# A change to a kernel

A Trainium2 kernel in Tile. Each change is traced through the code before it is run; then its result is given, and at the end why.

## The inputs

From the reference program:

~~~python
D_MODEL = 1024
BATCH = 1
SEQ = 1024
DEPTH = 2
DEC_BATCH = 1
DEC_SEQ = 256
PAST_LEN = 128
GRID_W = 64
HEAD_DIM = 64
N_Q_HEADS = 8
N_KV_HEADS = 2
Q_PER_KV = N_Q_HEADS // N_KV_HEADS
Q_WIDTH = N_Q_HEADS * HEAD_DIM
KV_WIDTH = N_KV_HEADS * HEAD_DIM
SG_GROUPS = 8
SG_GROUP_DIM = 64
SG_WIDTH = SG_GROUPS * SG_GROUP_DIM
CHUNK = 128
Q_BLOCK = 128
D_FF = 2048
CONV_W = 3
ROPE_THETA = 10000.0
EPS = 1e-6
IN_WIDTH = Q_WIDTH + 2 * KV_WIDTH + 2 * SG_WIDTH + 2 * D_MODEL
kernel_name = "hybrid_gqa_gmlp_convffn_encoder"
_drawn_inputs = setup_inputs
def setup_inputs(seed: int = 0) -> dict:
    key = jax.random.key(seed)
    ks = jax.random.split(key, 20)
    f32 = jnp.float32
    def nrm(k, shape, fan_in):
        return jax.random.normal(k, shape, f32) * (fan_in ** -0.5)
    def gain(k, shape):
        return 1.0 + 0.02 * jax.random.normal(k, shape, f32)
    return {
        "x_prompt": jax.random.normal(ks[0], (BATCH, SEQ, D_MODEL), f32),
        "x_sample": jax.random.normal(ks[1], (DEC_BATCH, DEC_SEQ, D_MODEL), f32),
        "attn_norm_g": gain(ks[2], (DEPTH, D_MODEL)),
        "w_in": nrm(ks[3], (DEPTH, D_MODEL, IN_WIDTH), D_MODEL),
        "q_norm_g": gain(ks[4], (DEPTH, HEAD_DIM)),
        "k_norm_g": gain(ks[5], (DEPTH, HEAD_DIM)),
        "sg_norm_g": gain(ks[6], (DEPTH, SG_WIDTH)),
        "sg_w": nrm(ks[7], (DEPTH, SG_GROUPS, CHUNK, CHUNK), CHUNK),
        "sg_b": gain(ks[8], (DEPTH, SG_GROUPS, CHUNK)),
        "w_branch_a": nrm(ks[9], (DEPTH, Q_WIDTH, D_MODEL), Q_WIDTH),
        "w_branch_b": nrm(ks[10], (DEPTH, SG_WIDTH, D_MODEL), SG_WIDTH),
        "w_mix_out": nrm(ks[11], (DEPTH, D_MODEL, D_MODEL), D_MODEL),
        "ffn_norm_g": gain(ks[12], (DEPTH, D_MODEL)),
        "w_up": nrm(ks[13], (DEPTH, D_MODEL, 2 * D_FF), D_MODEL),
        "conv_w": nrm(ks[14], (DEPTH, CONV_W, 2 * D_FF), CONV_W),
        "conv_b": 0.02 * jax.random.normal(ks[15], (DEPTH, 2 * D_FF), f32),
        "w_down": nrm(ks[16], (DEPTH, D_FF, D_MODEL), D_FF),
        "final_norm_g": gain(ks[17], (D_MODEL,)),
    }
def setup_inputs(seed=0):
    import zlib
    import numpy as np
    out = dict(_drawn_inputs(seed))
    spreads = {}
    factors = {'attn_norm_g': 2.934,
     'q_norm_g': 8.0,
     'k_norm_g': 8.0,
     'sg_norm_g': 5.447,
     'sg_b': 5.84,
     'ffn_norm_g': 2.788,
     'conv_b': 2.707,
     'final_norm_g': 2.871}
    for name, (base, spread) in spreads.items():
        noise = np.random.default_rng([zlib.crc32(name.encode()), seed]).standard_normal(out[name].shape)
        drawn = base * np.exp(spread * noise) if base else spread * noise
        out[name] = __import__('jax').numpy.asarray(drawn.astype(out[name].dtype))
    for name, factor in factors.items():
        out[name] = (out[name] * factor).astype(out[name].dtype)
    return out
~~~

## The kernel

This version passes the check below. Parts that the changes do not touch are left out, as marked.

~~~python
import math
from contextlib import ExitStack
import numpy as np
import concourse.bass as bass
import concourse.tile as tile
from concourse import mybir
from concourse._compat import with_exitstack
from concourse.masks import make_identity
F32 = mybir.dt.float32
F32R = mybir.dt.float32r
AF = mybir.ActivationFunctionType
ALU = mybir.AluOpType
AX = mybir.AxisListType
P = 128
D = 1024
S_P, S_S = 1024, 256
NT = S_P + S_S
# ... lines 18 to 25 left out
GO = (0, 512, 1024)
GN = (512, 512, 256)
# ... lines 28 to 35 left out
class FM:
    def __init__(self, alloc, nk, dt, name):
        self.nk, self.dt, self.name, self.alloc = nk, dt, name, alloc
        self.slots = [None, None, None]
    def per(self, g):
        return min(self.nk, 2 if g < 2 else 4)
    def make(self, g):
        if self.slots[g] is None:
            per = self.per(g)
            self.slots[g] = [
                self.alloc([P, per, GN[g]], self.dt, f"{self.name}_{g}_{i}")
# ... lines 47 to 49 left out
    def slot(self, g, i):
        return self.slots[g][i]
# ... lines 52 to 65 left out
class SOp:
    def __init__(self, alloc, np, name):
        self.alloc, self.np, self.name = alloc, np, name
        self.a, self.b, self.c, self.d = ([None] * np for _ in range(4))
        self.s = None
    def pair(self, x, i):
        t = getattr(self, x)
        t[i] = [self.alloc([P, 2, 512], F32R, f"{self.name}{x}{j}{i}") for j in "hl"]
        return t[i]
    def b22(self, i):
        self.d[i] = self.alloc([P, 2, 512], F32R, f"{self.name}d{i}")
        return self.d[i]
    def sample(self):
        n = self.np // 2
        self.s = [[self.alloc([P, 4, 256], F32R, f"{self.name}s{j}{i}") for i in range(n)] for j in "hl"]
        return self.s
# ... lines 82 to 91 left out
def encoder_trunk(ctx, tc, xT, wts, sgw, sgb, cvec, qkg, rope, yT):
# ... lines 93 to 96 left out
    tpool = ctx.enter_context(tc.tile_pool(name="tpool", bufs=5))
# ... lines 98 to 100 left out
    def psum_layout(doubles):
        while psum:
            psum.pop().release()
        if doubles is None:
            return
        for n, bufs in (("p2", doubles), ("p1", 8 - 2 * doubles)):
            if bufs:
                psum.append(
# ... lines 109 to 114 left out
        return tpool.tile(shape, dt, name=name, tag="t")
    def two():
        return psum[0].tile([P, S_P], F32, name="two", tag="two")
# ... lines 118 to 138 left out
    class Weights:
# ... lines 140 to 146 left out
        def fetch(self, upto):
            while self.nst < min(upto, DEPTH * TILES_PER_LAYER):
                for _ in self.fetch_parts(1):
                    pass
        def fetch_parts(self, parts):
# ... lines 152 to 156 left out
            for j in range(parts):
                c = slice(j * n, (j + 1) * n)
                nc.sync.dma_start(out=t[:, c], in_=wts[i][:, c])
                yield
        def presum(self, eng=None):
# ... lines 162 to 165 left out
            eng = eng or nc.gpsimd
            ta, tb = self.st[r], self.st[r + 1]
            a11, a21, a12, a22 = ta[:, :512], ta[:, 512:], tb[:, :512], tb[:, 512:]
            eng.tensor_tensor(out=a22, in0=a21, in1=a22, op=ALU.add)
            eng.tensor_tensor(out=a21, in0=a11, in1=a21, op=ALU.subtract)
            eng.tensor_tensor(out=a11, in0=a22, in1=a11, op=ALU.subtract)
            eng.tensor_tensor(out=a12, in0=a12, in1=a11, op=ALU.subtract)
        def split(self, engs, parts=1):
            i = self.nsp
            kind, r = plan[i]
            src = r + (kind in "bd")
            self.fetch(src + 1)
            if kind == "c":
                self.presum()
            st = self.st[src]
            if kind in "pcd":
                self.st.pop(src)
# ... lines 183 to 187 left out
            for j in range(parts):
                c = slice(j * n, (j + 1) * n)
                nc.scalar.copy(out=hi[:, c], in_=st[:, c])
                engs[i % len(engs)].tensor_tensor(
                    out=lo[:, c], in0=st[:, c], in1=hi[:, c].bitcast(F32), op=ALU.subtract
# ... lines 193 to 195 left out
                yield
        def ensure(self, upto, engs=None):
            while self.nsp < min(upto, len(plan)):
                for _ in self.split(engs or (nc.gpsimd,)):
                    pass
        def __getitem__(self, i):
            return self.hl[i]
    W = Weights()
    both = (nc.vector, nc.gpsimd)
    def wk(i, j, n):
        hi, lo = W[i]
# ... lines 207 to 213 left out
    def split_lo(out, in_, hi, eng):
        eng.tensor_tensor(out=out, in0=in_, in1=hi.bitcast(F32), op=ALU.subtract)
    def rsqrt_small(dst, src, n):
        nc.gpsimd.tensor_tensor(out=dst, in0=src, in1=nhalf[:, :n], op=ALU.pow)
    deferred = []
    def pop_deferred():
        if deferred:
            deferred.pop(0)()
    def flush_deferred():
        while deferred:
            deferred.pop(0)()
    rstd_t = cpool.tile([P, 16], F32, name="rstd_t")
    class Norm:
# ... lines 227 to 230 left out
        def parts(self, g, k):
# ... lines 232 to 236 left out
            nc.vector.scalar_tensor_tensor(
                out=self.hlo.ch(g, k), in0=xs, scalar=gk, in1=hi.bitcast(F32),
                op0=ALU.mult, op1=ALU.subtract,
            )
        def squares(self, g, i, eng=None, later=False):
            n = GN[g]
            eng = eng or nc.gpsimd
            sq = talloc([P, 2, n], F32, f"sq{i}")
            if g < 2:
                src = self.x.slot(g, i)
            else:
                src = self.x.slot(2, i // 2)[:, 2 * (i % 2) : 2 * (i % 2) + 2, :]
            nc.scalar.activation(out=sq, in_=src, func=AF.Square)
            if i == 0:
                self.acc[g] = sq
            def add():
                acc = self.acc[g]
                if i > 0:
                    eng.tensor_tensor(out=acc, in0=acc, in1=sq, op=ALU.add)
                if i == 3:
                    eng.tensor_tensor(out=acc[:, 0], in0=acc[:, 0], in1=acc[:, 1], op=ALU.add)
# ... lines 258 to 260 left out
        def pair(self, g, i):
            if self.hhi is not None:
                self.parts(g, 2 * i)
                self.parts(g, 2 * i + 1)
            self.squares(g, i)
        def stat(self, g):
            n = GN[g]
            nt = n // P
            acc = self.acc.pop(g)
# ... lines 270 to 282 left out
        def spread(self, g):
# ... lines 284 to 287 left out
            nc.vector.tensor_tensor(
                out=r2[:, 1, :nt], in0=r, in1=r2[:, 0, :nt].bitcast(F32), op=ALU.subtract
# ... lines 290 to 296 left out
        def bcast(self, g):
            n = GN[g]
            ps = one()[:, :n]
            d = self.diag.pop(g)
# ... lines 301 to 308 left out
        def finish(self, g, y):
            n, per = GN[g], self.x.per(g)
            rb = self.rb[:, GO[g] : GO[g] + n]
            def step(k):
# ... lines 313 to 321 left out
                nc.sync.dma_start(
                    out=y[k * P : (k + 2) * P, GO[g] : GO[g] + n].rearrange("(c p) n -> p c n", p=P),
                    in_=self.x.slot(g, k // per)[:, o : o + 2],
# ... lines 325 to 336 left out
    def times(out, ps, in1):
        return [
            lambda: nc.vector.tensor_tensor(out=out[:, :S_P], in0=ps[0], in1=in1[:, :S_P], op=ALU.mult),
            lambda: nc.vector.tensor_tensor(
                out=out[:, S_P:], in0=ps[1][:, :S_S], in1=in1[:, S_P:], op=ALU.mult
            ),
        ]
    def run(fs):
        for f in fs:
            f()
    def token_rows(ps, t, wi, per, n):
        for k in range(8):
            token_k(ps, t, k, wi, per, n)
            yield k
# ... lines 351 to 355 left out
    def move_x(src, dst, xx, g, load, only=None):
        per = xx.per(g)
        for i in range(8 // per) if only is None else (only,):
            d = (src if load else dst)[i * per * P : (i + 1) * per * P, GO[g] : GO[g] + GN[g]].rearrange(
                "(c p) n -> p c n", p=P
            )
            if load:
                nc.sync.dma_start(out=xx.slot(g, i), in_=d)
            else:
                nc.sync.dma_start(out=d, in_=xx.slot(g, i))
# ... lines 366 to 370 left out
    first_tile = W.fetch_parts(2)
    for k in range(2):
# ... lines 373 to 375 left out
        next(first_tile)
    nc.sync.dma_start(out=cv[:, C_FFN:], in_=cvec[:, C_FFN:])
    for i in range(1, 4):
        move_x(xT, None, x, 0, True, only=i)
        W.fetch(min(i + 1, 3))
    first_split = W.split((nc.vector,), 2)
    for k in range(2):
        norm.parts(0, k)
        next(first_split)
    next(first_split, None)
    for i in range(1, 4):
        norm.parts(0, 2 * i)
        norm.parts(0, 2 * i + 1)
        W.ensure(i + 1, both)
# ... lines 390 to 393 left out
    for l in range(DEPTH):
# ... lines 395 to 406 left out
        W.ensure(wb0 + 4)
        vsn = [salloc([P, 2, 512], F32, f"vsn{t}") for t in range(NTILE // 2)]
        vps = {}
        def vs_mm(t, last=False):
            vps[t] = one()
            for k in token_rows(vps[t], t, wb0, 2, 512):
                if last and k % 2 == 1:
                    W.ensure(wb0 + 4 + k // 2 + 1, both)
        def vs_post(t):
            dst = vsn[t // 2][:, t % 2]
            nc.scalar.activation(
                out=dst, in_=vps.pop(t), func=AF.Gelu_apprx_tanh, scale=rstd_t[:, t : t + 1]
# ... lines 419 to 429 left out
        if l == 0:
# ... lines 431 to 437 left out
            for i in range(4):
                norm.pair(1, i)
# ... lines 440 to 450 left out
            for i in range(4):
                norm.pair(2, i)
# ... lines 453 to 491 left out
        def spatial(c, gu):
# ... lines 493 to 513 left out
            for g in range(3):
                hi = ushi.ch(g, c)
                src = gu[:, GO[g] : GO[g] + GN[g]]
                split_hi(hi, src)
                split_lo(uslo.ch(g, c), src, hi, nc.gpsimd)
        for c in range(4):
            wi = wb0 + 4 + c
            ps = feature_chunk(lambda k: wk(wi, k, P), hhi, hlo, 8)
            run(late)
            late = []
            W.ensure(wi + 4)
            gu = talloc([P, NT], F32, "gu")
            run(times(gu, ps, norm.rb))
# ... lines 527 to 530 left out
        for c in range(8):
# ... lines 532 to 534 left out
            if c % 2 == 0:
                W.ensure(gbi + 4)
            sg = talloc([P, NT], F32, "sgb")
            run(times(sg, ps, norm.rb))
            nc.scalar.activation(out=sg, in_=sg, func=AF.Sigmoid)
            ps = feature_chunk(lambda k: wk(wbi, (c % 2) * 4 + k, P), ushi, uslo, 4)
            if c % 2 == 1:
                W.ensure(gbi + 4)
            run(times(sg, ps, sg))
            d = dpool.tile([P, NT], F32, name=f"tbd{l}_{c}")
            nc.sync.dma_start(out=d, in_=sg)
            tb_d.append(d)
        ushi = uslo = None
        rA, rB = [], []
        for i in range(2):
# ... lines 550 to 558 left out
            rA.append(r[:, 0])
            rB.append(r[:, 1])
        base = wb0 + 20
        for c in range(8):
            ps = feature_chunk(lambda k: wk(base + c, k, P), hhi, hlo, 8)
            W.ensure(base + c + 4)
            sg = talloc([P, NT], F32, "sga")
            run(times(sg, ps, norm.rb))
            nc.scalar.activation(out=sg, in_=sg, func=AF.Sigmoid)
            d = dpool.tile([P, NT], F32, name=f"gad{l}_{c}")
            nc.sync.dma_start(out=d, in_=sg)
            ga_d.append(d)
        def rope1(src, nh, i, t, tmp):
            n = nh * HD
            pos = t if t < 8 else t - 8
            sq, t1 = tmp[:, 0:n], tmp[:, n : 2 * n]
            nc.scalar.activation(out=sq, in_=src, func=AF.Square, scale=rstd_t[:, t : t + 1])
            ss = smpool.tile([P, 8], F32, name="qss", tag="qss")
            r = smpool.tile([P, 8], F32, name="qr", tag="qr")
            t3 = t1.rearrange("p (h d) -> p h d", d=HD)
            rx = rstd_t[:, t : t + 1]
            nc.vector.tensor_tensor(
                out=t3, in0=src.rearrange("p (h d) -> p h d", d=HD),
# ... lines 582 to 593 left out
            s4 = src.rearrange("p (h f b d) -> p h f b d", f=2, b=2, d=16)
# ... lines 595 to 601 left out
            return (t1, sq), r[:, :nh]
        def rope2(ts, r, nh):
            t1, sq = ts
            nc.gpsimd.tensor_tensor(out=t1, in0=t1, in1=sq, op=ALU.add)
            t3 = t1.rearrange("p (h d) -> p h d", d=HD)
# ... lines 607 to 616 left out
        def first_queries(a, b):
            a.ps, b.ps = one(), one()
            for h in range(2):
                for job in (a, b):
                    for k in range(4 * h, 4 * h + 4):
                        token_k(job.ps, job.t, k, qi, 2, 512)
                    if h == 1 or job is b:
                        yield
        class QTile:
            def __init__(self, t):
                self.t = t
            def mm(self):
                self.ps = one()
                for _ in token_rows(self.ps, self.t, qi, 2, 512):
                    yield
# ... lines 632 to 636 left out
            def tr(self):
# ... lines 638 to 648 left out
                for j in range(2):
                    nc.vector.tensor_tensor(
                        out=q[halves[1 - j], :, j], in0=pst[halves[j]],
                        in1=q[halves[j], :, j].bitcast(F32), op=ALU.subtract,
                    )
                qT[self.t] = q.rearrange("p i j n -> p (i j) n")
        class KVTile:
            def __init__(self, t):
                self.t = t
            def mm(self):
                self.ps = one()
                for _ in token_rows(self.ps[:, :256], self.t, kvi, 4, 256):
                    pass
            def s1(self):
# ... lines 663 to 677 left out
                nc.vector.scalar_tensor_tensor(
                    out=dst[:, :, HD:P], in0=v3, scalar=rx, in1=dst[:, :, 0:HD].bitcast(F32),
                    op0=ALU.mult, op1=ALU.subtract,
# ... lines 681 to 683 left out
            def tr(self):
# ... lines 685 to 693 left out
                for h in range(2):
                    for j in range(2):
                        nc.vector.tensor_tensor(
                            out=k[h][j][halves[1 - j]], in0=pst[halves[h]],
                            in1=k[h][h][halves[h]].bitcast(F32), op=ALU.subtract,
                        )
        ohi, olo = FM(salloc, 4, F32R, "oh"), FM(salloc, 4, F32R, "ol")
        class Unit:
# ... lines 702 to 722 left out
            def expo(self, a):
# ... lines 724 to 729 left out
                s = smpool.tile([P, 1], F32, name="sm", tag="sm")
# ... lines 731 to 742 left out
            def transposes(self, a):
# ... lines 744 to 747 left out
                elif self.pT is None:
                    self.pT = []
                    for b in range(0, nb, 4):
                        n = min(4, nb)
                        self.pT.append(
                            [salloc([P, n, 256], F32R, "pTh"), salloc([P, n, 256], F32R, "pTl")]
                        )
                for b in range(0, nb, 4):
# ... lines 756 to 764 left out
                    nc.vector.tensor_tensor(
                        out=lo, in0=ps[:, :n], in1=hi.bitcast(F32), op=ALU.subtract
# ... lines 767 to 791 left out
            def out3(self):
# ... lines 793 to 798 left out
                nc.gpsimd.tensor_tensor(
                    out=olo.tok(self.t, self.hp), in0=ot[:, 1], in1=hi.bitcast(F32), op=ALU.subtract
# ... lines 801 to 830 left out
        W.ensure(qi + 2)
# ... lines 832 to 840 left out
        W.ensure(qi + 4, both)
        mm = first_queries(jobs[n], jobs[n + 1])
        next(mm)
        jobs[n - 2].tr()
        jobs[n - 1].s2()
        next(mm)
        jobs[n].s1()
        next(mm)
# ... lines 849 to 853 left out
        def do(c, i):
            nonlocal step
            if c == "m":
                if i not in mms:
                    mms[i] = jobs[i].mm()
                next(mms[i])
            elif c in "tu":
                jobs[i - 2].tr()
            elif c == "v":
                jobs[i - 1].tr()
            elif c in "23":
                jobs[i - 1].s2()
            elif c == "1":
                jobs[i].s1()
            elif i >= n + 3:
# ... lines 869 to 878 left out
        for n in range(step, nh):
            attention_step(n)
            if 24 <= n < 40:
                if n % 4 == 0:
                    prep = W.split((nc.gpsimd,), 4)
                next(prep)
# ... lines 885 to 905 left out
        def operand(n, name):
            out = []
            for g in range(2):
                out.append(FMR([salloc([P, 2, 512], F32R, f"{name}h{g}") for _ in range(n // 2)],
                               [salloc([P, 2, 512], F32R, f"{name}l{g}") for _ in range(n // 2)]))
            s2 = [salloc([P, 2, 2, 256], F32R, f"{name}2") for _ in range(n // 2)]
            out.append(FMR([a[:, 0] for a in s2], [a[:, 1] for a in s2]))
            return out
        def put(op, k, buf):
            for g in range(3):
                src = buf[:, GO[g] : GO[g] + GN[g]]
                split_hi(op[g].hi(k), src)
                split_lo(op[g].lo(k), src, op[g].hi(k), nc.gpsimd)
        def merge(c, tile_i, op, k, later, mid=None):
# ... lines 920 to 924 left out
            a, b = gates.pop(c)
# ... lines 926 to 929 left out
            fs = times(a, ps, a) + [
# ... lines 931 to 933 left out
            if later:
                deferred.extend(fs)
            else:
                run(fs)
# ... lines 938 to 946 left out
        def round_mid(op, tile_i, xx):
            wblock = lambda oc, k: wk(tile_i + oc // 4, (oc % 4) * 2 + k, P)
            for oc in range(8):
                for g in range(3):
                    accumulate(op, g, oc, wblock, xx)
                if oc % 4 == 3:
                    W.ensure(tile_i + oc // 4 + 4)
            flush_deferred()
        def round_last(op, tile_i, xx, nm, final=False, hook=None, order=None):
# ... lines 956 to 958 left out
            W.ensure(tile_i + n)
            order = order or ((0, 1, 2) if final else GORDER)
            eng = nc.vector if final else nc.gpsimd
            add = None
            for gi, g in enumerate(order):
                p = order[gi - 1] if gi else None
                for oc in range(8):
# ... lines 966 to 969 left out
                    if hook is not None:
                        hook(gi, g, oc)
                        continue
                    if final and gi and oc == 2:
                        nm.stat(p)
                        nm.spread(p)
                    if final and gi and oc == 3 + gi:
                        nm.bcast(p)
                        deferred.extend(nm.finish(p, yT))
                    if not final and gi == 1 and oc == 4:
                        nm.stat(p)
                    if oc % 2 == 1:
                        if nm.hhi is not None:
                            nm.parts(g, oc - 1)
                            nm.parts(g, oc)
                        if final:
                            add = nm.squares(g, oc // 2, eng, True)
                        elif gi > 0:
                            nm.squares(g, oc // 2, eng)
                    if not final and gi == 0 and oc == 7:
                        for i in range(4):
                            nm.squares(g, i, eng)
                    if not final and gi == 2 and oc == 1:
                        nm.spread(order[0])
                    if gi == 2 and oc % per == per - 1:
                        W.ensure(tile_i + 4 + oc // per + 1, (nc.vector,))
            if final:
                add()
                pop_deferred()
                nm.stat(2)
                flush_deferred()
                nm.spread(2)
                nm.bcast(2)
                run(nm.finish(2, yT))
            flush_deferred()
        load_gates(0)
        for g in range(3):
            x.make(g)
            move_x(xs_dram, None, x, g, True)
        wi = wb0 + 34
        m0 = operand(2, "m0")
        merge(0, wi, m0, 0, False, mid=last_pv)
        load_gates(1)
        units = heads = None
        merge(1, wi, m0, 1, False)
        W.ensure(wi + 4)
        m1 = operand(2, "m1")
        merge(2, wi + 1, m1, 0, False)
        merge(3, wi + 1, m1, 1, True)
        W.ensure(wi + 5)
        round_mid(m0, wi + 2, x)
        m0 = None
        m2 = operand(4, "m2")
        for c in range(4, 8):
            merge(c, wi + 4 + (c - 4) // 2, m2, c - 4, c == 7)
            if c % 2 == 1:
                W.ensure(wi + 8 + (c - 4) // 2)
        round_mid(m1, wi + 6, x)
        kG = vG = qT = m1 = None
        norm = Norm(x, C_FFN + 8 * l, None, None)
        hop = SOp(salloc, 4, "h")
        xs2 = dpool.tile([D, NT], F32, name="xmid")
        def hnorm(g, k):
            xk = x.ch(g, k)
            nc.vector.scalar_tensor_tensor(
                out=xk, in0=xk, scalar=cv[:, norm.gcol + k : norm.gcol + k + 1],
                in1=norm.rb[:, GO[g] : GO[g] + GN[g]], op0=ALU.mult, op1=ALU.mult,
            )
        def split2(t, src, eng):
            split_hi(t[0], src)
            split_lo(t[1], src, t[0], eng)
        def h_sample(i):
            for k in range(4 * i, 4 * i + 4):
                hnorm(2, k)
            if i == 0:
                hop.sample()
            split2((hop.s[0][i], hop.s[1][i]), x.slot(2, i), nc.gpsimd)
# ... lines 1047 to 1066 stand in the diff
            i = oc // 2
            if oc % 2 == 1 and not (g == 2 and oc % 4 == 1):
                move_x(None, xs2, x, g, False, only=i if g < 2 else oc // 4)
            if oc % 2 == 1:
                norm.squares(g, i, nc.gpsimd if gi == 2 and oc < 4 else nc.vector)
            if gi == 0:
                if oc % 2 == 1:
                    W.ensure(wi + 13 + i)
            elif gi == 1:
                if oc == 2:
                    norm.stat(1)
                elif oc == 3:
                    norm.spread(1)
                    W.presum()
                elif oc == 5:
                    norm.bcast(1)
                    W.ensure(wi + 17)
                elif oc > 5:
                    h_pair(1, oc - 6)
            else:
                if oc == 0:
                    norm.stat(2)
                    h_pair(1, 2)
                elif oc == 1:
                    norm.spread(2)
                    h_pair(1, 3)
                elif oc == 2:
                    norm.bcast(2)
                    h_sample(0)
                elif oc == 3:
                    h_sample(1)
                elif oc < 6:
                    for q in (2 * oc - 8, 2 * oc - 7):
                        b22(x.slot(1, q), q, hop, nc.gpsimd)
                    if oc == 5:
                        W.ensure(wi + 18)
        W.ahead = 4
        round_last(m2, wi + 8, x, norm, hook=h_hook, order=(1, 2, 0))
        wi += 12
        m2 = ohi = olo = None
        class Product:
            def __init__(self, v, b0, op):
                self.v, self.b0, self.op = v, b0, op
                self.x = self.y = self.z = self.s = None
            def w(self, what, i):
                t, half = LEFT[what]
                hi, lo = W[self.v[t]]
                o = half * 512 + (self.b0 + i) * P
                return hi[:, o : o + P], lo[:, o : o + P]
            def mm(self, out, left, right, more=False):
                for i in range(self.op.np):
                    whi, wlo = self.w(left, i)
                    bhi, blo = self.op.get(right, i)
                    mm3(out, whi, wlo, bhi, blo, not more and i == 0, i == self.op.np - 1, more)
            def first(self):
                self.x, self.y = one(), one()
                for i in range(self.op.np):
                    for out, left, right in ((self.x, "A11", "B11"), (self.y, "A12", "B21")):
                        mm3(out, *self.w(left, i), *self.op.get(right, i), i == 0, i == self.op.np - 1)
            def direct_steps(self):
                self.s = one()
                n = 2 * self.op.np
                for m, ws in enumerate((("A11", "A12"), ("A21", "A22"))):
                    out = self.s[:, 256 * m : 256 * m + 256]
                    for k in range(n):
                        mm3(out, *self.w(ws[k % 2], k // 2), *self.op.smp(k), k == 0, k == n - 1)
                        if k % (n // 2) == n // 2 - 1:
                            yield
            def direct(self):
                for _ in self.direct_steps():
                    pass
            def p6(self):
                self.mm(self.x, "S2", "T2", True)
            def p5(self):
                self.z = one()
                self.mm(self.z, "S1", "T1")
            def p7(self):
                self.mm(self.x, "S3", "T3", True)
            def p4(self):
                self.mm(self.y, "A22", "T4")
            def p3(self):
                self.mm(self.z, "S4", "B22", True)
        final = l == DEPTH - 1
        actd = dpool.tile([DFF, NT], F32, name="actd")
        class Up:
            def __init__(self, j, v):
                self.j, self.p = j, Product(v, 0, hop)
                self.raw = [None, None]
                self.raw_s = None
                self.dst = [None, None]
                self.tap = [None, None]
            def alloc_raw(self, m):
                if self.raw[m] is None:
                    if self.j == 0:
                        t = talloc([P, NT], F32, "raw")
                        self.raw[m] = t[:, :S_P]
                    else:
                        self.raw[m] = salloc([P, S_P], F32, "raw")
                return self.raw[m]
            def part(self, m, half):
                return self.alloc_raw(m)[:, 512 * half : 512 * half + 512]
            def snap(self, m, half):
                nc.scalar.copy(out=self.part(m, half), in_=self.p.x)
            def add(self, m, half, ps, src=None):
                o = self.part(m, half)
                nc.vector.tensor_tensor(out=o, in0=o if src is None else src, in1=ps, op=ALU.add)
            def sample(self):
                if self.raw_s is None:
                    self.raw_s = salloc([P, 2, S_S], F32, "raw_s")
                nc.scalar.copy(out=self.raw_s, in_=self.p.s.rearrange("p (m n) -> p m n", n=S_S))
            def c22(self):
                self.snap(1, 0)
                self.add(1, 1, self.p.z, self.part(1, 0))
            def c21(self):
                self.add(1, 0, self.p.y)
            def c12(self):
                self.add(0, 1, self.p.z)
            def conv(self, m):
                c = self.j + 16 * m
                c0 = C_CW + l * 96 + c
                w0, w1, w2 = (cv[:, c0 + 32 * i : c0 + 32 * i + 1] for i in range(3))
                bias = cv[:, C_CB + l * 32 + c : C_CB + l * 32 + c + 1]
                d = self.dst[m] = talloc([P, NT], F32, "conv")
                r, rs = self.raw[m], self.raw_s[:, m]
                nc.scalar.activation(out=d[:, :S_P], in_=r, func=AF.Identity, scale=w1, bias=bias)
                nc.scalar.activation(out=d[:, S_P:], in_=rs, func=AF.Identity, scale=w1, bias=bias)
                self.tap[m] = (w0, w2)
            def taps(self, m):
                d, r, rs = self.dst[m], self.raw[m], self.raw_s[:, m]
                for src, o, n in ((r, 0, S_P), (rs, S_P, S_S)):
                    for shift, w in ((-1, self.tap[m][0]), (1, self.tap[m][1])):
                        a, b = (1, n) if shift < 0 else (0, n - 1)
                        nc.vector.scalar_tensor_tensor(
                            out=d[:, o + a : o + b], in0=src[:, a + shift : b + shift], scalar=w,
                            in1=d[:, o + a : o + b], op0=ALU.mult, op1=ALU.add,
                        )
                self.raw[m] = None
            def gelu(self):
                nc.scalar.activation(out=self.dst[0], in_=self.dst[0], func=AF.Gelu_apprx_tanh)
            def act(self):
                g, v = self.dst
                nc.vector.tensor_tensor(out=v, in0=v, in1=g, op=ALU.mult)
                nc.sync.dma_start(out=actd[self.j * P : (self.j + 1) * P], in_=v)
                self.dst = self.raw_s = None
        class Round:
            def __init__(self, r, alloc):
                self.r, self.alloc = r, alloc
                self.op = SOp(salloc, 2, f"a{r}")
            def load(self):
                rows = slice(4 * self.r * P, (4 * self.r + 4) * P)
                self.e = [self.alloc([P, 2, 512], F32, "ae") for _ in range(2)]
                self.o = [self.alloc([P, 2, 512], F32, "ao") for _ in range(2)]
                self.sm = salloc([P, 4, S_S], F32, "as")
                for i in range(2):
                    for t, o in ((self.e[i], 0), (self.o[i], 512)):
# ... lines 1222 to 1254 stand in the diff
                def step(h, i):
                    t = [salloc([P, 2, 512], F32R, f"{n}{j}{h}{i}") for j in "hl"]
# ... lines 1257 to 1263 stand in the diff
        psum_layout(0)
        def group_tiles(j):
            return [v0 + i for i in ((0, 1, 4, 5), (2, 3, 6, 7))[j]] if j < 2 else [v0 + 4 * j + i for i in range(4)]
        ups = [Up(j, group_tiles(j)) for j in range(2)]
        d0, d1 = (u.p.direct_steps() for u in ups)
        next(d0)
        next(d0)
        norm.stat(0)
        next(d0)
        next(d0)
        norm.spread(0)
        next(d1)
        norm.bcast(0)
        for _ in d1:
            pass
        los = []
        for i in range(4):
            h_pair(0, i)
            run(los)
            los = split_both(hop.pair("a", i), x.slot(0, i))
        run(los)
        for u in ups:
            u.p.first()
        los = []
        for i in range(4):
# ... lines 1289 to 1299 stand in the diff
                split_hi(h[:, j], e[:, j])
                split_lo(lo[:, j], e[:, j], h[:, j], eng)
        for u in ups:
            u.sample()
        ups[1].snap(0, 0)
        W.presum(nc.vector)
        W.ensure(v0 + 7)
        x = None
        for u in ups:
            u.add(0, 0, u.p.y)
        prev = None
        rounds = [Round(r, salloc if r == 0 else talloc) for r in range(4)]
        for j in range(16):
            v = v0 + 4 * j
            if j < 2:
                u = ups[j]
            else:
                u = Up(j, group_tiles(j))
                u.p.first()
                u.p.direct()
# ... lines 1320 to 1325 stand in the diff
                if j > 1:
                    u.snap(0, 0)
                    W.ensure(v + 4)
                prev.taps(0)
                prev.gelu()
                if j > 1:
                    u.add(0, 0, u.p.y)
                prev.taps(1)
                prev.act()
                if j > 1:
                    u.sample()
# ... lines 1337 to 1351 stand in the diff
            u.p.p3()
            u.c12()
            prev = u
        x = FM(salloc, 8, F32, "xd")
# ... lines 1356 to 1376 stand in the diff
            rd = rounds[r]
            nx = rounds[r + 1]
            for q in range(2):
                ps = [Product(range(wi, wi + 4), 2 * m, rd.op) for m in range(2)]
                for m, p in enumerate(ps):
                    k = 4 * q + 2 * m
                    p.first()
                    p.direct()
                    add_x(0, k, p.x)
                    add_x(0, k, p.y)
                    add_x(2, k, p.s[:, :256])
# ... lines 1388 to 1421 stand in the diff
            norm = Norm(x, C_ATT + 8 * (l + 1), hhi, hlo)
        else:
            hhi = hlo = None
            norm = Norm(x, C_FIN, None, None)
        rounds = rd = nx = None
        round_last(last, wi, x, norm, final)
        psum_layout(None if final else 2)
        last = None
def _pack_weights(w_in, wa, wb, wm, wu, wd):
    w_in = w_in.reshape(8, P, -1)
    out = []
    def cols(w, c0, n, ks):
        return w[ks, :, c0 : c0 + n].transpose(1, 0, 2).reshape(P, -1)
    def kblock(w, c0):
        return cols(w, c0, P, slice(0, 8))
    for i in range(4):
        out.append(cols(w_in, CVS, 512, slice(2 * i, 2 * i + 2)))
    for c in range(4):
        out.append(kblock(w_in, CU + c * P))
    def branch(w, c):
        w4 = w.reshape(4, P, D)
        return np.concatenate([cols(w4, (c + j) * P, P, slice(0, 4)) for j in range(2)], axis=1)
    for c in range(0, 8, 2):
        out.append(kblock(w_in, CGB + c * P))
        out.append(branch(wb, c))
        out.append(kblock(w_in, CGB + (c + 1) * P))
    for c in range(8):
        out.append(kblock(w_in, CGA + c * P))
    for i in range(2):
        out.append(cols(w_in, CK, 256, slice(4 * i, 4 * i + 4)))
    for i in range(4):
        out.append(cols(w_in, CQ, 512, slice(2 * i, 2 * i + 2)))
    def rnd(w, r):
        wr = w.reshape(-1, P, D)[2 * r : 2 * r + 2]
        a = wr.reshape(2, P, 8, P).transpose(1, 2, 0, 3)
        return [a[:, :4].reshape(P, 1024), a[:, 4:].reshape(P, 1024)]
    out.append(branch(wa, 0))
    out.append(branch(wa, 2))
    out.extend(rnd(wm, 0))
    out.append(branch(wa, 4))
    out.append(branch(wa, 6))
    out.extend(rnd(wm, 1))
    def last4(w):
        w = w.transpose(1, 2, 0, 3)
        return [w[:, 2 * i : 2 * i + 2].reshape(P, 1024) for i in range(4)]
    out.extend(last4(wm.reshape(8, P, 8, P)[4:]))
    def group(w, ks, ms):
        for par in range(2):
            blocks = [
                w[k[par], :, m[j] * P : (m[j] + 1) * P] for j in range(2) for m in ms for k in ks
            ]
            out.append(np.concatenate(blocks, axis=1))
    wu = wu.reshape(8, P, -1)
    for j in range(16):
        group(wu, [(2 * i, 2 * i + 1) for i in range(4)], [(j, 16 + j)])
    wd3 = wd.reshape(16, P, D)
    for r in range(3):
        for q in range(2):
            ks = [(4 * r + 2 * i, 4 * r + 2 * i + 1) for i in range(2)]
            group(wd3, ks, [(4 * q + 2 * m, 4 * q + 2 * m + 1) for m in range(2)])
    out.extend(last4(wd.reshape(16, P, 8, P)[12:]))
    return np.stack(out)
def _rope_tables():
    half = HD // 2
    t = np.arange(S_P)
    freq = np.float32(10000.0) ** (-np.arange(0, half, 2).astype(np.float32) / np.float32(half))
    freq = freq.astype(np.float32)
    ar = (t // GRID_W).astype(np.float32)[:, None] * freq[None, :]
    ac = (t % GRID_W).astype(np.float32)[:, None] * freq[None, :]
    cos = np.concatenate([np.cos(ar), np.cos(ar), np.cos(ac), np.cos(ac)], axis=1)
    sin = np.concatenate([-np.sin(ar), np.sin(ar), -np.sin(ac), np.sin(ac)], axis=1)
    tab = np.stack([cos, sin]).astype(np.float32).reshape(2, 8, P, HD)
    return np.ascontiguousarray(tab.transpose(2, 0, 1, 3))
def _layout(i):
    f = {k: np.asarray(v) for k, v in i.items()}
    a = {}
    a["xT"] = np.ascontiguousarray(np.concatenate([f["x_prompt"][0], f["x_sample"][0]], axis=0).T)
# ... lines 1499 to 1528 left out
def kernel(**inputs):
# ... lines 1530 to 1537 left out
    for name in _INS:
        arr = lay[name]
        arrays[f"in_{name}_dram"] = arr
        args.append(
            nc.dram_tensor(f"in_{name}_dram", arr.shape, mybir.dt.from_np(arr.dtype), kind="ExternalInput").ap()
        )
    args.append(nc.dram_tensor("out_0_dram", (D, NT), F32, kind="ExternalOutput").ap())
# ... lines 1545 to 1548 left out
    return (
        np.ascontiguousarray(y[:S_P])[None],
        np.ascontiguousarray(y[S_P:])[None],
    )
~~~

## The check

Each version is built for the chip and then run in the instruction-level simulator with its race detector on. The run must end, and the outputs must be finite and agree with the reference within bounds. A version can fail by a data race, a semaphore race, a deadlock, NaN or inf, wrong values, a read of memory that it has not written, or a refusal by the build. The simulator fills memory that was never written with NaN and refuses most reads of bytes that still belong to an earlier tile. Tile gives a tile its slot at its first write; tiles of one tag take their slots in the order in which the code first writes them, while other ready work may be reordered; a deadlock over slots is found when the kernel is built.

## Change 1, to the kernel above

~~~diff
--- before.py
+++ after.py
@@ -1047,20 +1047,24 @@
         def h_pair(g, i):
             for k in (2 * i, 2 * i + 1):
                 hnorm(g, k)
-        def split_both(t, src):
+        def split_both(t, src, dve=0):
             split_hi(t[0], src)
             return [
                 lambda j=j, e=e: split_lo(t[1][:, j], src[:, j], t[0][:, j], e)
-                for j, e in ((0, nc.vector), (1, nc.gpsimd))
+                for j, e in ((dve, nc.vector), (1 - dve, nc.gpsimd))
             ]
         def b22(o, i, op, eng):
             d = op.b22(i)
             split_hi(d[:, 0], o[:, 1])
             split_lo(d[:, 1], o[:, 1], d[:, 0], eng)
-        def sums_first(e, o, eng):
-            eng.tensor_tensor(out=e[:, 0], in0=o[:, 0], in1=e[:, 0], op=ALU.subtract)
-            eng.tensor_tensor(out=o[:, 0], in0=o[:, 1], in1=o[:, 0], op=ALU.subtract)
-            eng.tensor_tensor(out=o[:, 1], in0=o[:, 1], in1=e[:, 0], op=ALU.subtract)
+        def sums_first(e, o, eng, steps=False):
+            todo = [
+                lambda out=out, a=a, b=b: eng.tensor_tensor(out=out, in0=a, in1=b, op=ALU.subtract)
+                for out, a, b in (
+                    (e[:, 0], o[:, 0], e[:, 0]), (o[:, 0], o[:, 1], o[:, 0]), (o[:, 1], o[:, 1], e[:, 0])
+                )
+            ]
+            return todo if steps else run(todo)
         def sum_t4(e, o, eng):
             eng.tensor_tensor(out=e[:, 1], in0=e[:, 1], in1=o[:, 1], op=ALU.subtract)
         def h_hook(gi, g, oc):
@@ -1222,33 +1226,27 @@
                         rr = slice((4 * self.r + 2 * i) * P, (4 * self.r + 2 * i + 2) * P)
                         nc.sync.dma_start(out=t, in_=actd[rr, o : o + 512].rearrange("(c p) n -> p c n", p=P))
                 nc.sync.dma_start(out=self.sm, in_=actd[rows, S_P:].rearrange("(c p) n -> p c n", p=P))
-            def sample(self):
+            def sample(self, eng):
                 s = self.op.sample()
-                split2((s[0][0], s[1][0]), self.sm, nc.gpsimd)
+                split2((s[0][0], s[1][0]), self.sm, eng)
                 self.sm = None
-            def pairs(self, x, src):
+            def pairs(self, x):
                 los = []
                 for i in range(2):
-                    los += split_both(self.op.pair(x, i), src[i])
+                    los += split_both(self.op.pair(x, i), (self.o if x == "c" else self.e)[i], 1 if x == "c" else 0)
                 run(los)
+            def early(self):
+                self.pairs("a")
+                self.sample(nc.vector)
+                for i in range(2):
+                    b22(self.o[i], i, self.op, nc.vector)
             def sums(self):
+                out = []
                 for i in range(2):
-                    b22(self.o[i], i, self.op, nc.gpsimd)
-                for i in range(2):
-                    sums_first(self.e[i], self.o[i], nc.vector)
-                    sum_t4(self.e[i], self.o[i], nc.vector)
-            def early(self):
-                self.pairs("a", self.e)
-                self.sample()
-            def b(self):
-                self.pairs("b", self.e)
-            def c(self):
-                self.pairs("c", self.o)
-            def steps(self, direct):
-                if direct:
-                    return [self.load] + [None] * 5 + self.direct_steps()
-                return [self.load, None, lambda: self.pairs("a", self.e), self.sample, self.sums] + [None] * 8 + [
-                    self.b, self.c]
+                    e, o = self.e[i], self.o[i]
+                    out += sums_first(e, o, nc.vector, True)
+                    out.append(lambda e=e, o=o: sum_t4(e, o, nc.vector))
+                return out
             def direct_steps(self):
                 n = f"a{self.r}"
                 g = [[[None] * 2, [None] * 2] for _ in range(2)]
@@ -1257,7 +1255,7 @@
                     g[h][0][i], g[h][1][i] = t
                     run(split_both(t, (self.e, self.o)[h][i]))
                 def smp():
-                    self.sample()
+                    self.sample(nc.gpsimd)
                     self.plain = [FMR(*g[0]), FMR(*g[1]), FMR(self.op.s[0], self.op.s[1], 4)]
                 return [smp] + [lambda h=h, i=i: step(h, i) for h in range(2) for i in range(2)]
         v0 = wi
@@ -1289,11 +1287,14 @@
             sums_first(x.slot(0, i), x.slot(1, i), nc.vector)
             sum_t4(x.slot(0, i), x.slot(1, i), nc.gpsimd)
             run(los)
-            los = split_both(hop.pair("c", i), x.slot(1, i))[::-1]
-            if i == 2:
+            los = split_both(hop.pair("c", i), x.slot(1, i), 1)
+            if i == 1:
                 ups[0].snap(0, 0)
         run(los)
+        ups[0].p.p6()
         for i in range(4):
+            if i == 2:
+                ups[0].snap(0, 1)
             e = x.slot(0, i)
             h, lo = hop.pair("b", i)
             for j, eng in ((0, nc.vector), (1, nc.gpsimd)):
@@ -1320,6 +1321,9 @@
             if j == 1:
                 u.p.p6()
                 u.snap(0, 1)
+                u.p.p5()
+                u.p.p7()
+                u.c22()
             if j > 0:
                 prev.conv(0)
                 prev.conv(1)
@@ -1337,15 +1341,16 @@
                 W.ensure(v + 5)
             if j == 15:
                 rounds[0].load()
-            if j != 1:
+            if j > 1:
                 u.p.p6()
                 u.snap(0, 1)
-            u.p.p5()
-            u.p.p7()
-            u.c22()
+            if j != 1:
+                u.p.p5()
+                u.p.p7()
+                u.c22()
+            W.ensure(v + (8 if j == 0 else 6))
             if j == 15:
                 rounds[0].early()
-            W.ensure(v + (8 if j == 0 else 6))
             W.presum()
             u.p.p4()
             u.c21()
@@ -1356,21 +1361,19 @@
         for g in (0, 2, 1):
             x.make(g)
             move_x(xs2, None, x, g, True)
-        rounds[0].sums()
-        rounds[0].c()
-        rounds[0].b()
+        run(rounds[0].sums())
+        rounds[0].pairs("c")
+        rounds[0].pairs("b")
         hop = None
         def add_x(g, k, ps):
             dst = x.ch(g, k)
             nc.vector.tensor_tensor(out=dst, in0=dst, in1=ps, op=ALU.add)
         wi = v0 + 64
         last = None
-        todo = [
-            lambda: (prev.conv(0), prev.conv(1)), lambda: prev.taps(0), prev.gelu, lambda: prev.taps(1), prev.act,
-        ]
-        def pop_todo():
-            if todo:
-                f = todo.pop(0)
+        todo = []
+        def pop(fs):
+            if fs:
+                f = fs.pop(0)
                 if f is not None:
                     f()
         for r in range(3):
@@ -1388,34 +1391,47 @@
                     add_x(2, k + 1, p.s[:, 256:])
                     if m == 0:
                         W.ensure(wi + 4)
-                        if r or q:
-                            pop_todo()
+                    if r == 0 and q == 1:
+                        prev.conv(m)
+                        prev.taps(m)
+                        (prev.act if m else prev.gelu)()
                 W.ensure(wi + 5)
                 if q == 0:
-                    todo += nx.steps(r == 2)
+                    if r < 2:
+                        nx.load()
+                        todo += [None, None, lambda: nx.pairs("a"), None, lambda: nx.sample(nc.gpsimd), None,
+                                 lambda: b22(nx.o[0], 0, nx.op, nc.vector), lambda: b22(nx.o[1], 1, nx.op, nc.vector)]
+                elif r < 2:
+                    todo += nx.sums()
+                else:
+                    nx.load()
+                    todo += [None] * 4 + nx.direct_steps()
                 for m, p in enumerate(ps):
                     k = 4 * q + 2 * m
                     p.p6()
                     add_x(1, k, p.x)
-                    pop_todo()
+                    pop(todo)
                     p.p5()
                     p.p7()
                     add_x(1, k + 1, p.x)
                     add_x(1, k + 1, p.z)
-                    pop_todo()
+                    pop(todo)
                     if m == 1:
                         W.ensure(wi + 6)
                         W.presum()
                     p.p4()
                     add_x(0, k + 1, p.x)
                     add_x(0, k + 1, p.y)
-                    pop_todo()
+                    pop(todo)
                     p.p3()
                     add_x(1, k, p.z)
-                    pop_todo()
+                    pop(todo)
                 wi += 4
             while todo:
-                pop_todo()
+                pop(todo)
+            if r < 2:
+                nx.pairs("c")
+                nx.pairs("b")
         last = nx.plain
         if not final:
             hhi, hlo = FM(salloc, 8, F32R, "hhn"), FM(salloc, 8, F32R, "hln")
~~~

### Trace

1. Hunks in diff order.
- `split_both` gains `dve`, choosing which half goes to the vector engine. `sums_first` can return its steps.
- `Round`: `sample` takes an engine; `pairs` picks its own source; `early` also makes `b22`; `sums` returns a list; `steps` is removed.
- `direct_steps` passes `nc.gpsimd` to `sample`.
- Layer prologue: `split_both(..., 1)` for `c`, `snap(0, 0)` at `i == 1`, and `ups[0].p.p6()` and `snap(0, 1)` before the `j` loop.
- `j` loop: for `j == 1`, `p5/p7/c22` move ahead of `prev.conv`. At 15, `early` follows `W.ensure`.
- Down rounds: block 15's convolution moves to `r == 0, q == 1`; the load moves to the start of the second half of `q == 0` (or of `q == 1` for `r == 2`); pairs c and b run after the round.

2. Are the new lambdas bound correctly? `lambda out=out, a=a, b=b` freezes the views, and `eng` is the argument of one call. `return todo if steps else run(todo)` runs them at once for the prologue call. `lambda e=e, o=o: sum_t4(...)` is frozen too. `dve` 0 gives halves 0 and 1 to vector and GpSimd, and 1 gives the reverse. Each half is written once either way.

3. Do the in-place sums still follow the reads of the raw values? With e = (B11, B21) and o = (B12, B22), the order is e0 = o0-e0, o0 = o1-o0, o1 = o1-e0, e1 = e1-o1. For round 0, `early` reads e through `pairs("a")` and o[:,1] through `b22` before `run(rounds[0].sums())`. For rounds 1 and 2 the `q == 0` list holds pairs a, sample, b22, b22. It has eight entries, and `q == 0` makes 2 x 4 = 8 pops, so it is empty before `todo += nx.sums()`. The sums add 4 x 2 = 8 entries and `q == 1` pops eight. `nx.pairs("c")` reads o and `nx.pairs("b")` reads e after that. The values match.

4. Early `p6` for `ups[0]`: who has written its operands? T2 is the c pair of all four indices; the last lows are issued by `run(los)` just before `p6`. The left operand S2 is the presummed first tile, from `a11 = a22 - a11` in `presum`. By `group_tiles(0)` = v0+0, 1, 4, 5 it should be tile v0+4; the table `LEFT` is not printed. In `h_hook`, `wi` is 12 below v0, so `W.ensure(wi + 17)` splits through v0+4 and `W.ensure(wi + 18)` through v0+5. Both precede the prologue, so the operand exists.

5. Does `p6` destroy a value still wanted? `self.mm(self.x, "S2", "T2", True)` accumulates on x. `snap(0, 0)` copies A11·B11 at `i == 1`, before `p6` in code order, and Tile orders that read against the write. `snap(0, 1)` at `i == 2` copies the sum before `p7`, which is issued only in the `j = 0` trip. `add(0, 0, u.p.y)` precedes `p4`. For j = 0, `if j > 1` skips a second `p6`, and `if j != 1` still issues p5, p7 and c22 once.

6. The j = 1 trip: p6, snap, p5, p7, c22, then `prev.conv`. S1 should lie in the fourth tile, v0+7. `W.ensure(v + (8 if j == 0 else 6))` in trip j = 0 splits through v0+7, so it is ready. PSUM tag: even if block 0 still held x, y, z, s and block 1 x, y, s, the new z would be the eighth of eight buffers. `raw[1]` of block 1 is now allocated beside block 0's `raw_s`: raw0, raw1, raw_s, raw_s, four tiles. Trip j = 2 already holds raw0 of block 2 with raw0, raw1 and raw_s of block 1, also four.

7. Trip j = 15: `early` asks for four a tiles, two sample tiles and two d tiles, where it used to take six. The a (8), s (4) and c (8) tiles of `hop` have had their last readers by `p7`, ahead of it in code. The bound on `salloc` is not printed, but the growth is two tiles with twenty released.

8. Tag "t" in the down rounds: does it run out? `tpool` has five buffers. `rounds[1]` uses `talloc`, and `nx.load()` at `r = 0, q = 0` takes four for ae and ao. At `q = 1, m = 0`, `prev.conv(0)` takes the fifth. At m = 1, `prev.conv(1)` wants a sixth. Its companion `dst[0]` lives until `act`, which needs `dst[1]`. So the slot must come from ae or ao, whose last readers are sums, pairs c and pairs b, later in the code. Formerly the two conv tiles came before the load and `act` freed them first.

9. Is that a closed cycle? Sums depend on pairs a and b22, which are done in `q == 0`. Pairs c and b write `salloc` tiles, and no earlier `salloc` tile in the printed order awaits `conv(1)`. The products p6 to p3 and `add_x` need PSUM and weights, not `dst[1]`. No "t" tile stands between `conv(1)` and pairs b; the next are those of `rounds[2].load()`, after it. So sums and pairs may be scheduled while `conv(1)` is held, since other ready work may be reordered; that frees ae and ao, and then `conv(1)`, `taps(1)` and `act` go on. The dependency graph has no cycle, though this relies on later work overtaking a held instruction.

10. Can the overtaking work be starved of `salloc` space? It needs eight tiles for c and b of round 1. Block 15's `raw[1]` and `raw_s` stay held, two more than before. Ten of round 0's sixteen operand tiles drain as p6 to p3 run, and its e, o and all of `hop` are already dead. Formerly c and b were written before round 0's products ended, so the demand is not plainly larger. The pool's total is left out.

11. Does `rounds[3]` read a written row 15? `act` is issued at r = 0, and `nx.load()` for round 3 at r = 2, q = 1. Tile tracks the DRAM tile `actd`, which meets the Trainium skill's DMA page: a dependent DMA must wait for the earlier one's completion. The nine direct steps after four `None` are finished by `while todo`, before `last = nx.plain`.

12. Engine legality: the added vector work reads and writes SBUF, and the PSUM reads stay on the scalar and vector engines, so GpSimd touches no PSUM, as the Trainium skill's PSUM page requires. Same-bank access of x by the matmuls and the snaps is serialized by Tile.

13. Weighing: arithmetic, operand order and weight readiness close. The riskiest new access is the first write of `dst[1]` in `prev.conv(1)` with five "t" buffers held. It closes only because sums and the `nx.pairs("c")`, `nx.pairs("b")` calls do not depend on it. A slot deadlock at build is the one serious alternative; the forecast leans to a pass.

Verdict before the run: it passes the check (chance of passing: 60 in 100).

### Result

The version deadlocked.

~~~text
DeadlockException: Deadlock detected!
Tile conv_11768 (needed by I-11769, InstActivation from kernel.py::1195) is waiting for a slot of tag 't' of pool 'tpool' (bufs=5); all of that tag's slots are held by ae_11550, ae_11551, ao_11552, ao_11553, conv_11717.
If the tiles on a line above must be live at the same time, raise bufs= for their tag or give some of them another tag.
  line 1561, in kernel: with _tile.TileContext(nc) as tc:
~~~

## Trying a fix

Step 8 found it: `ae_11550` to `ao_11553` are round 1's four loads and `conv_11717` is block 15's first convolution, so `conv_11768` wants a sixth of five slots. The `q == 1` condition is at fault. Finishing block 15 at `q == 0`, before `nx.load()`, frees both convolution tiles first.

~~~diff
--- before.py
+++ after.py
@@ -1392,5 +1392,5 @@
                     if m == 0:
                         W.ensure(wi + 4)
-                    if r == 0 and q == 1:
+                    if r == 0 and q == 0:
                         prev.conv(m)
                         prev.taps(m)
~~~

Block 15 now holds two "t" tiles while round 0's sources sit in `salloc`, and `act` precedes `nx.load()` in code, so its release needs nothing later. The four loads then fit. Rounds 2 and 3 load after the preceding round's c and b pairs. Both raw tiles and `raw_s` also die earlier. The remaining risk is a hidden `salloc` shortage from the wider early work, since that bound is left out; a pass is likely. Chance of passing: 85 in 100.

The patched version passed the check.

The run confirms that with block 15 finished at `q == 0`, no slot deadlock remains and no second fault shows in the check; the patched version was not run on a chip. The patch cures the fault. It gives up the change's placing of block 15's convolutions beside the first products of the `q == 1` half. Keeping them there and moving round 1's `nx.load()`, with the `todo` entries that read its tiles, behind `prev.act` is another place to mend, untested.

## Why change 1 failed

The deciding rule, from the code's order and the deadlock message: where only work later in the code releases the slot that a first write needs, that work must be able to finish while the first write is held. Here the build found that it was not. The loaded tiles still had readers in `nx.sums()`, `nx.pairs("c")` and `nx.pairs("b")`, all later than the waiting convolution. The message does not say what held those readers back.

Before the change, the `todo` list of round 0 put `prev.act` ahead of `nx.steps`, whose first entry is `self.load`. The convolution tiles were therefore released by work that stood before the loads.

On a chip. The build stops while the instructions are being ordered, so no program exists and nothing reaches a chip.

The trace in hindsight. Step 8 counted the holders and the sixth request correctly. Step 9 then closed it wrongly with "sums and pairs may be scheduled while `conv(1)` is held, since other ready work may be reordered". That "may" was taken as a guarantee that later work would drain the slots. Its "The dependency graph has no cycle" left out the order in which each engine issues its work under `tc.manual_schedule()`, so it could not support that conclusion. Step 13 repeats the conclusion.

Step 9 also claimed that "no earlier `salloc` tile in the printed order awaits `conv(1)`". Block 15's `raw[1]` and `raw_s` are `salloc` tiles, and their last readers are `conv(1)` and `taps(1)`; step 10 itself says they stay held. So the sentence does not hold for releases. The message names no waiting `salloc` tile, so it does not show that this pool took part.

Step 10 was also wrong that c and b of round 1 were formerly written before round 0's products ended. The old `todo` list held 5 + 15 = 20 entries in round `r == 0`, and the two halves popped 8 + 9 = 17. `self.b` and `self.c` therefore ran in `while todo`, after the last `p3`. Step 11 miscounted: `direct_steps` returns five steps, so nine is the count with the four `None` entries. The slip in step 11 does not bear on the deadlock. The one in step 10 concerns `salloc` demand, and the printed lines do not show whether that demand played a part.

The patched version moves only the condition of block 15's three calls and passes, which bears out the order of code as the point to check. It also ends block 15's `raw[1]` and `raw_s` earlier, so its pass does not tell whether `salloc` space helped to hold the later readers back.

To carry over. When a change moves loads ahead of other users of a shared tag, count the live tiles at each first write, and check whether a slot is freed by work that stands earlier in the code. If only later work frees it, check also that this work waits for nothing behind the held write, slots of other pools included. Permission to reorder does not show that by itself.
